# A change to a kernel

A Trainium2 kernel in raw Bass. Each change is traced through the code before it is run; then its result is given, and at the end why.

## The inputs

From the reference program:

~~~python
D_MODEL = 1024
BATCH = 1
SEQ = 256
DEPTH = 2
N_MIXERS = 2
N_SSM_LAYERS = (DEPTH + 1) // 2
N_ATTN_LAYERS = DEPTH // 2
SSM_WIDTH = D_MODEL
SSM_GROUP = 16
SSM_GROUPS = SSM_WIDTH // SSM_GROUP
SSM_STATE = 64
DT_MIN = 1e-3
DT_MAX = 1e-1
HEAD_DIM = 128
N_HEADS = D_MODEL // HEAD_DIM
ATTN_WIDTH = N_HEADS * HEAD_DIM
ROT_DIM = HEAD_DIM // 4
ROPE_THETA = 500000.0
MOBA_BLOCK = 256
MOBA_TOPK = 3
Q_CHUNK = 128
NORM_EPS = 1e-6
MLA_HEADS = 8
MLA_NOPE = 64
MLA_ROPE = 32
MLA_V = 64
MLA_Q_RANK = 256
MLA_KV_RANK = 128
Q_BLOCK = 128
CONV_CH = 512
CONV_WIDTH = 31
RET_HEADS = 4
RET_DK = 128
RET_DV = 256
RET_CHUNK = 128
FFN_HIDDEN = -(-8 * D_MODEL // (3 * 256)) * 256
N_BRANCH = 3
ROPE_BASE = 10000.0
EPS = 1e-6
IN_SPLITS = (MLA_Q_RANK, MLA_KV_RANK, MLA_ROPE, 2 * CONV_CH,
             RET_HEADS * RET_DK, RET_HEADS * RET_DK, RET_HEADS * RET_DV, RET_HEADS * RET_DV,
             N_BRANCH * D_MODEL)
_drawn_inputs = setup_inputs
def setup_inputs(seed=0):
    out = dict(first_inputs(seed))
    for name, value in second_inputs(seed + 1).items():
        if name != "x":
            out[name + "_2"] = value
    return out
def setup_inputs(seed=0):
    import zlib
    import numpy as np
    out = dict(_drawn_inputs(seed))
    spreads = {}
    factors = {'norm_g': 3.538,
     'ssm_a_re': 43.493,
     'ssm_b_glu': 8.0,
     'attn_q_gain': 8.0,
     'attn_k_gain': 8.0,
     'ln_ffn_post_2': 16.783,
     'mla_q_norm_2': 21.819,
     'mla_kv_norm_2': 8.0,
     'conv_ln_g_2': 22.512,
     'conv_ln_b_2': 23.856,
     'ret_gn_g_2': 27.552,
     'ln_mix_post_2': 8.0,
     'ln_ffn_pre_2': 3.658,
     'conv_b_dw_2': 8.0,
     'ret_decay_logits_2': 29.72}
    for name, (base, spread) in spreads.items():
        noise = np.random.default_rng([zlib.crc32(name.encode()), seed]).standard_normal(out[name].shape)
        drawn = base * np.exp(spread * noise) if base else spread * noise
        out[name] = __import__('jax').numpy.asarray(drawn.astype(out[name].dtype))
    for name, factor in factors.items():
        out[name] = (out[name] * factor).astype(out[name].dtype)
    return out
~~~

## The kernel

This version passes the check below. Parts that the changes do not touch are left out, as marked.

~~~python
import math
from contextlib import ExitStack
import numpy as np
import concourse.bass as bass
from concourse import mybir
F32 = mybir.dt.float32
F32R = mybir.dt.float32r
I32 = mybir.dt.int32
ALU = mybir.AluOpType
ACT = mybir.ActivationFunctionType
AX = mybir.AxisListType.X
P = 128
SEQ = 256
TT = SEQ // P
D = 1024
DT = D // P
EPS = 1e-6
GROUPS, GROUP, STATE = 64, 16, 64
SUB = 8
NSUB = SEQ // SUB
Q = GROUPS // 2
PARTS = 4
PQ = Q // PARTS
PCOLS = D // PARTS
JB = P // NSUB
GB = GROUPS // PARTS // JB
# ... lines 27 to 32 left out
CONV, TAPS = 512, 31
PAD = TAPS // 2
RH, RDK, RDV = 4, 128, 256
# ... lines 36 to 38 left out
R = 4
SLOT = 1024
WHOLE = 16
# ... lines 42 to 44 left out
        slots = [(k, min(2, ktiles - k)) for k in range(0, ktiles, 2)]
# ... lines 46 to 65 left out
    slot, off, table, slots = 0, 0, {}, []
    for c, (name, width, parts) in enumerate(chunks):
        table[name] = dict(index=c, width=width, first=slot, n=len(parts))
# ... lines 69 to 78 left out
C_ID, C_MASK = 0, 128
# ... lines 80 to 85 left out
N_CONST = C_INVM + ROPE // 2
# ... lines 87 to 108 left out
PI_IN = 3.1415925
# ... lines 110 to 113 left out
        self.n += 1
        return 1
# ... lines 116 to 122 stand in the diff
    ctx = ExitStack()
    with ctx:
        def sb(name, shape, dt=F32, scope=None):
            return (scope or ctx).enter_context(nc.sbuf_tensor(name, shape, dt))
        def sem(name):
            return ctx.enter_context(nc.semaphore(name))
        raw = sb("weights_raw", [P, R, SLOT])
        with ExitStack() as s0:
            c_alt = sb("c_mats_alt", [P, 4, PQ, SUB * GROUP], F32, s0)
            f0 = sb("hn_F", [P, DT, SEQ], F32, s0)
            bcq = sb("ssm_by_pair", [P, 4, Q, GROUP], F32, s0)
        w_hi = sb("weights_hi", [P, R, SLOT], F32R)
        w_lo = sb("weights_lo", [P, R, SLOT], F32R)
        const = sb("consts", [P, N_CONST])
        ident = const[:, C_ID:C_ID + P]
        xT = sb("x_T", [P, TT, D])
        hT = sb("h_T", [P, TT, D])
        gains = sb("gains", [P, 2, D])
        junk = sb("junk", [P, D])
        stat = sb("stat", [P, 256])
        minus_half = sb("minus_half", [P, 16])
# ... lines 144 to 150 left out
            toep = sb("toeplitz", [P, 2, SUB, PCOLS], F32, s0)
        f_hi = sb("act_F_hi", [P, DT, SEQ], F32R)
        f_lo = sb("act_F_lo", [P, DT, SEQ], F32R)
# ... lines 154 to 156 left out
            ab = sb("ssm_ab", [P, 2, Q], F32, s1)
# ... lines 158 to 164 left out
            b_mat = sb("b_mats", [P, 2, PQ, SUB * GROUP], F32, s1)
            c_mat = sb("c_mats", [P, 4, PQ, SUB * GROUP], F32, s1)
# ... lines 167 to 174 left out
            taps_sb = sb("taps", [P, 2 * P], F32, s1)
# ... lines 176 to 241 left out
        mixed_bank = [ctx.enter_context(nc.psum_tensor(f"mixed{i}", [P, 512], F32)) for i in range(2)]
        consts_in, ssm_in = sem("consts_in"), sem("ssm_in")
        x_in4 = [sem(f"x_in{k}") for k in range(DT // 2)]
        dt_in, places_in = sem("dt_in"), sem("places_in")
        col_rows_in, cols_turned, cols_copied = sem("col_rows_in"), sem("cols_turned"), sem("cols_copied")
        d_pattern_made = sem("d_pattern_made")
        pairs_ordered = sem("pairs_ordered")
        minus_powers_made = sem("minus_powers_made")
# ... lines 250 to 255 stand in the diff
        lo_made = sem("weights_lo_made")
        slot_used = sem("slots_used")
# ... lines 258 to 260 left out
        mixed = sem("mixed_ready")
        dt_exp = sem("dt_exp")
        norm_sums = sem("norm_sums")
        norm_roots = sem("norm_roots")
        rows_normed = sem("rows_normed")
        ssm_rates = sem("ssm_rates")
        ssm_mag = sem("ssm_mag")
# ... lines 268 to 270 left out
        sines = sem("sines")
        turn_base = sem("turn_base")
# ... lines 273 to 276 left out
        b_mats_made = sem("b_mats_made")
# ... lines 278 to 293 left out
        gelu_made = sem("gelu_made")
# ... lines 295 to 365 left out
        ssm_mats_in = sem("ssm_mats_in")
# ... lines 367 to 372 left out
        dve_steps = sem("dve_steps")
        pool_steps = sem("pool_steps")
# ... lines 375 to 377 left out
        mix_at, turn_at = {}, {}
        stat_cols = {}
        def stats_of(name, n):
            if name not in stat_cols:
                stat_cols[name] = (sum(k for _, k in stat_cols.values()), n)
            a = stat_cols[name][0]
            return stat[:, a:a + n]
# ... lines 385 to 416 left out
        def gain_row(eng, name):
            n = gain_no[name]
# ... lines 419 to 425 stand in the diff
                while state[0] < min(n, NS):
                    make(state[0])
                    state[0] += 1
# ... lines 429 to 435 stand in the diff
        def _(pe):
            pos = 0
            acc_user = [None, None]
            mix_user = [None, None]
            def whole_slot(s, par, first, last):
                pe.wait_ge(raw_in[pos % R], 16 * (pos // R + 1))
# ... lines 442 to 482 left out
            def run(n):
                nonlocal pos
                for _ in range(n):
                    s = slots[pos]
# ... lines 487 to 493 stand in the diff
                    else:
                        pe.wait_ge(lo_made, pos + 1 - WHOLE)
# ... lines 496 to 510 left out
                    i.then_inc(slot_used, 1)
                    acc_user[par] = s["chunk"]
                    pos += 1
            def mix(name, who, value):
                n = len(mix_at)
                mix_at[name] = (n, pos)
                if mix_user[n % 2]:
# ... lines 518 to 524 stand in the diff
                    nonlocal fed
                    while fed < upto:
                        fed += 1
# ... lines 528 to 535 stand in the diff
                        wait_turned(n - 1)
                    for t in range(TT):
                        who, value = ready(t, k)
                        pe.wait_ge(who, value)
                        for kk in range(min(2, ktiles - k)):
# ... lines 541 to 547 stand in the diff
                wait_turned(len(turn_at))
            def tiles_of(tensor):
                return lambda t, k: tensor[:, t, k * P:(k + 1) * P]
            pe.wait_ge(consts_in, 16)
# ... lines 552 to 566 stand in the diff
                for n in range(2):
                    a = n * P + (SUB - 1) * GROUP
                    i = pe.matmul(b[:, a:a + GROUP], ident, d_pat[:, 2 * qd + n, :], start=False, stop=True, skip_group_check=True)
                i.then_inc(mixed, 1)
                turned_b(qd, 0)
            def turned_b(qd, n):
# ... lines 573 to 576 left out
                i.then_inc(mixed, 1)
            def turned_taps_and_b(qd):
                pe.wait_ge(taps_out, qd + 1)
                b = mix(f"ssm{qd}.taps_T", taps_copied, qd + 1)
                for n in range(2):
                    i = pe.transpose(b[:, n * P:(n + 1) * P], taps_sb[:, n * P:(n + 1) * P], ident)
# ... lines 583 to 594 stand in the diff
                    pe.wait_ge(state_terms_read, qd)
# ... lines 596 to 605 stand in the diff
                i.then_inc(terms_made, 1)
            def own_steps(qd):
                pe.wait_ge(toeplitz_in, 16 * SUB * (qd + 1))
# ... lines 609 to 616 stand in the diff
                                  start=(g < 2), stop=False, skip_group_check=True)
            def states_part(qd):
# ... lines 619 to 626 stand in the diff
                            i = pe.matmul(o, st[rowsel, qd % 2, n // 2, q, :], cm[rowsel, n, q, :], start=False,
# ... lines 628 to 662 stand in the diff
            run(15)
# ... lines 664 to 786 left out
        def _(sp):
            def load_u(qd):
                sp.wait_ge(u_stored[qd // 2], 16 * TT)
                if qd > 1:
                    sp.wait_ge(u_ordered, qd - 1)
                sp.dma_start(u_sub[:, qd % 2, :, :],
                             u_scr[JB * qd:JB * (qd + 1)].rearrange("j (k m) d -> (j k) m d", m=SUB)).then_inc(u_sub_in[qd % 2], 16)
            def toeplitz(qd):
                sp.wait_ge(taps_copied, qd + 1)
                sp.wait_ge(toeplitz_zero, 1)
                if qd > 1:
                    sp.wait_ge(y_ready, 2 * qd - 2)
                taps = taps_T[:, :, :, :].rearrange("p q e c -> p (q e c)")
                for s in range(SUB):
                    sp.dma_start(toep[0:GROUP * (s + 1), qd % 2, s, :], taps[GROUP * (SUB - 1 - s):P, :]).then_inc(toeplitz_in, 16)
            def y_to_rows(qd):
                sp.wait_ge(gelu_made, qd + 1)
                sp.dma_start(y_scr[JB * qd:JB * (qd + 1)].rearrange("j (k l) d -> (j k) l d", l=SUB), y_sub[:, :, :]).then_inc(y_stored, 16)
                sp.wait_ge(y_stored, 16 * (qd + 1))
                cols = slice(qd * PCOLS, (qd + 1) * PCOLS)
# ... lines 807 to 825 stand in the diff
                if s in ssm_steps:
                    ssm_steps[s]()
                if s >= R + WHOLE:
                    sp.wait_ge(lo_made, s - R + 1 - WHOLE)
                elif s >= R:
                    sp.wait_ge(slot_used, s - R + 1)
                src = stream[d["off"]:d["off"] + P * n].rearrange("(p n) -> p n", p=P)
                sp.dma_start(raw[:, s % R, 0:n], src).then_inc(raw_in[s % R], 16)
# ... lines 834 to 838 left out
        def _(act):
            pos = 0
# ... lines 841 to 848 left out
            splits = splitter(make_hi)
# ... lines 850 to 854 left out
            def run(n):
                nonlocal pos
                for name, end in chunks_ending(pos, pos + n):
                    splits(end + R - 1)
                    evac(name)
                pos += n
            def turn_hi(name, dst, ktiles, scale=1.0, k0=0, begin=0, ahead=R - 1):
                for k in range(begin, ktiles, 2):
                    n, p = turn_at[f"{name}.{k // 2}"]
                    splits(p + ahead)
                    act.wait_ge(turned, n + 1)
                    nk = min(2, ktiles - k)
                    act.activation(dst[:, k0 + k:k0 + k + nk, :], turned_bank[n % 2][:, 0:nk * SEQ].rearrange("p (k t) -> p k t", t=SEQ),
                                   ACT.Copy, scale=scale).then_inc(turned_hi, 1)
# ... lines 869 to 880 left out
            def evac(name):
# ... lines 882 to 893 left out
                for t, b in enumerate(banks_of(act, name)):
# ... lines 895 to 938 left out
                    elif kind == "ffn." and t == 0:
                        n = HT // 2 * l + i
                        if n >= 2:
                            act.wait_ge(ffn_hid, n - 1)
# ... lines 943 to 948 stand in the diff
            act.activation(pdt[:, :], pdt[:, :], ACT.Exp).then_inc(dt_exp, 1)
            act.wait_ge(ssm_rates, 1)
            act.activation(par[:, 2, :], par[:, 0, :], ACT.Exp).then_inc(ssm_mag, 1)
            def gained(k):
                n = turn_at[f"hn.{k // 2}"][0]
                act.wait_ge(turned, n + 1)
                for kk in range(2):
# ... lines 956 to 978 stand in the diff
            def pair_c(qd):
                if qd > 0:
                    act.wait_ge(mixed, mix_at[f"ssm{qd - 1}.taps"][0] + 1)
# ... lines 982 to 986 left out
            def mixed_of(name):
                n = mix_at[name][0]
                act.wait_ge(mixed, n + 1)
                return mixed_bank[n % 2]
# ... lines 991 to 996 left out
            def taps(qd):
                b = mixed_of(f"ssm{qd}.taps")
                act.activation(taps_sb[:, :], b[:, 0:2 * P], ACT.Copy).then_inc(taps_out, 1)
                turned_b(qd, 0)
            def turned_taps_and_b(qd):
                b = mixed_of(f"ssm{qd}.taps_T")
                if qd > 0:
                    act.wait_ge(toeplitz_in, 16 * SUB * qd)
                act.activation(taps_T[:, :, :, :].rearrange("p q e c -> p (q e c)"), b[:, 0:2 * P], ACT.Copy).then_inc(taps_copied, 1)
                for n in range(1, 4):
                    turned_b(qd, n)
            def order_u(qd):
                act.wait_ge(u_sub_in[qd % 2], 16 * (qd // 2 + 1))
                if qd > 0:
                    act.wait_ge(mixed, mix_at[f"ssm{qd - 1}.u"][0] + 1)
                act.activation(u_by_group[:, :, :, :], u_sub[:, qd % 2, :, :].rearrange("p m (g c) -> p g m c", c=GROUP), ACT.Copy).then_inc(u_ordered, 1)
            def group_u(qd):
                b = mixed_of(f"ssm{qd}.u")
                if qd > 1:
                    act.wait_ge(y_ready, 2 * qd - 2)
                act.activation(u_group_F[:, qd % 2, :, :], b[:, :].rearrange("p (g k) -> p g k", k=P), ACT.Copy).then_inc(u_groups_copied, 1)
            def gelu_square(qd):
                if qd > 0:
                    act.wait_ge(gelu_made, qd)
                for e in range(2):
                    act.wait_ge(y_ready, 2 * qd + e + 1)
                    x = act.activation(gel[:, e, :], turned_bank[e][:, 0:2 * P], ACT.Square, scale=math.sqrt(0.044715))
                x.then_inc(y_squared, 1)
# ... lines 1025 to 1046 stand in the diff
            pair_c(3)
            group_u(2)
# ... lines 1049 to 1066 stand in the diff
            act.wait_ge(angles, 2)
            n = RDK + ROPE
            flat = scan_w[:, :, :, :].rearrange("p a q k -> p (a q k)")
            act.activation(flat[:, 2 * n:4 * n], flat[:, 2 * n:4 * n], ACT.Sin).then_inc(sines, 1)
# ... lines 1071 to 1074 left out
            def heads(tag, n_heads, dk, qk, probs, probs_t, stt, base, masked, spare, per_gap):
# ... lines 1076 to 1080 left out
                for i in range(n_heads + 1):
# ... lines 1082 to 1089 left out
                    if i < n_heads:
                        b = take(f"{tag}.s{i}")
                        act.wait_ge(max_found, base + i + 1)
                        for t in range(TT):
                            src, col, scale = ((a_s[:, i % 2, t, :], t, 1.0) if masked else
# ... lines 1095 to 1167 left out
        def _(dve):
# ... lines 1169 to 1185 left out
            def run(n):
                nonlocal pos
                for name, end in chunks_ending(pos, pos + n):
                    splits(end + R - 1)
                    evac(name)
                pos += n
            def turn_lo(name, hi, lo, ktiles, scale=1.0, k0=0, begin=0, ahead=R - 1):
                for k in range(begin, ktiles, 2):
                    n, p = turn_at[f"{name}.{k // 2}"]
                    splits(p + ahead)
                    dve.wait_ge(turned_hi, n + 1)
                    nk = min(2, ktiles - k)
                    dve.scalar_tensor_tensor(out=lo[:, k0 + k:k0 + k + nk, :].rearrange("p k t -> p (k t)"),
                                             in0=turned_bank[n % 2][:, 0:nk * SEQ], scalar=scale,
                                             in1=hi[:, k0 + k:k0 + k + nk, :].rearrange("p k t -> p (k t)").bitcast(F32),
                                             op0=ALU.mult, op1=ALU.subtract).then_inc(turned_lo, 1)
            def stt(o, a, s, b, op0=ALU.mult, op1=ALU.mult):
                return dve.scalar_tensor_tensor(out=o, in0=a, scalar=s, in1=b, op0=op0, op1=op1)
            def tt(o, a, b, op):
                return dve.tensor_tensor(o, a, b, op)
            def ts(o, a, s1_, s2_, op0, op1=None):
                return dve.tensor_scalar(o, a, s1_, s2_, op0, op1) if op1 else dve.tensor_scalar(o, a, s1_, s2_, op0)
            def cmul(o_r, o_i, a_r, a_i, b_r, b_i, w):
                tt(w[0], a_r, b_r, ALU.mult).then_inc(dve_steps, count())
                tt(w[1], a_i, b_i, ALU.mult).then_inc(dve_steps, count())
                tt(w[2], a_r, b_i, ALU.mult).then_inc(dve_steps, count())
                tt(w[3], a_i, b_r, ALU.mult).then_inc(dve_steps, count())
                dve.wait_ge(dve_steps, count.n)
                tt(o_r, w[0], w[1], ALU.subtract).then_inc(dve_steps, count())
                tt(o_i, w[2], w[3], ALU.add).then_inc(dve_steps, count())
                dve.wait_ge(dve_steps, count.n)
# ... lines 1217 to 1355 left out
            dve.wait_ge(sines, 1)
            dve.wait_ge(ssm_mag, 1)
            dve.wait_ge(dve_steps, count.n)
            c_, sn_, mag = par[:, 3, :], par[:, 4, :], par[:, 2, :]
# ... lines 1360 to 1371 stand in the diff
                by = [pw[:, c, k:k + 1, :].broadcast_to([P, n, Q]) for c in range(2)]
                cmul(pw[:, 0, k + 1:k + 1 + n, :], pw[:, 1, k + 1:k + 1 + n, :], *by,
# ... lines 1374 to 1378 left out
            for o, a, b, op in ((f_r, lr, li, ALU.add), (f_i, li, lr, ALU.subtract)):
# ... lines 1380 to 1382 left out
                tt(t1, t1, t2, op).then_inc(dve_steps, count())
                dve.wait_ge(dve_steps, count.n)
# ... lines 1385 to 1392 stand in the diff
                dve.tensor_copy(pwb[:, :, m, :], pf[:, :, SUB - 1 - m, :]).then_inc(dve_steps, count())
            dve.wait_ge(dve_steps, count.n)
            def c_mats(qd):
# ... lines 1396 to 1398 left out
                dve.wait_ge(pairs_ordered, 2)
# ... lines 1400 to 1408 left out
                tt(o[3], mi, cr, ALU.mult).then_inc(c_mats_made, 1)
# ... lines 1410 to 1415 stand in the diff
                pr, pi = (pwb[:, c, :, q0:q0 + PQ].rearrange("p m q -> p q m").unsqueeze(3).broadcast_to([P, PQ, SUB, GROUP]) for c in range(2))
                br, bi = (bcq[:, c, q0:q0 + PQ, :].unsqueeze(2).broadcast_to([P, PQ, SUB, GROUP]) for c in range(2))
# ... lines 1418 to 1431 left out
            def last_turns():
# ... lines 1433 to 1435 left out
                b_r, b_i = (ev[:, c, :].unsqueeze(2).broadcast_to([P, Q, n]) for c in range(2))
                w0, w1 = (junk[:, k * Q * n:(k + 1) * Q * n].rearrange("p (q k) -> p q k", k=n) for k in range(2))
                for o, x, y, op in ((0, b_r, b_i, ALU.subtract), (1, b_i, b_r, ALU.add)):
# ... lines 1439 to 1445 stand in the diff
                    i = tt(turn[:, o, :, n:2 * n], w0, w1, op)
# ... lines 1447 to 1489 left out
            def gelu_product(qd):
# ... lines 1491 to 1493 left out
                for g in range(GB):
                    half = slice((g // 2) * P, (g // 2 + 1) * P)
                    x = stt(y_sub[:, :, g * GROUP:(g + 1) * GROUP], gel[:, g % 2, half].rearrange("p (l c) -> p l c", c=GROUP), 1.0,
                            turned_bank[g % 2][:, half].rearrange("p (l c) -> p l c", c=GROUP), ALU.add)
                    if g < GB - 1:
# ... lines 1499 to 1533 stand in the diff
            for t in range(TT):
                stt(yT[:, t, :], zT[:, t, :], a[:, 2 + t:3 + t], yT[:, t, :]).then_inc(dve_steps, count())
# ... lines 1536 to 1542 left out
            def qk_norm_rope(i):
                a = stats_of(f"qk{i}", 16)
                dst = (qT, kT)[i // 2]
                part = slice((i % 2) * 512, (i % 2 + 1) * 512)
                for t in range(TT):
                    dve.wait_ge(squares_made, 2 * i + t + 1)
# ... lines 1549 to 1555 stand in the diff
                for t in range(TT):
                    for h in range(4):
# ... lines 1558 to 1564 stand in the diff
                    dve.wait_ge(attn_qk_roped, 2 * i)
# ... lines 1566 to 1577 left out
            def heads(tag, n_heads, dv, stt_, base, masked, scale_out, spare, per_gap, extra):
# ... lines 1579 to 1583 left out
                for i in range(n_heads + 1):
                    gap()
                    if i < n_heads:
# ... lines 1587 to 1589 left out
                        if masked:
                            src = a_s[:, i % 2, :, :]
# ... lines 1592 to 1820 left out
        def _(pool):
            count = Count()
            def tt(o, a, b, op):
                return pool.tensor_tensor(o, a, b, op)
            def load_gain(n):
                if n >= 4:
                    pool.wait_ge(GAINS[n - 2][1], GAINS[n - 2][2])
                pool.dma_start(gains[:, n % 2, :], rows[n, :].partition_broadcast(P)).then_inc(gain_in[n % 2], 16)
            def roots(o, sums, size, done):
                width = o.shape[1]
                pool.tensor_scalar(o, sums, 1.0 / size, EPS, ALU.mult, ALU.add).then_inc(pool_steps, count())
                pool.wait_ge(pool_steps, count.n)
                tt(o, o, minus_half[:, 0:width], ALU.pow).then_inc(done, 1)
            def roots_of_norm(no):
                a = stats_of(NORMS[no], 4)
# ... lines 1836 to 1857 stand in the diff
            while 2 * n < NSUB:
# ... lines 1859 to 1871 stand in the diff
                    tt(w0[:, :, 0:1].rearrange("p q k -> p (q k)"), v[:, 0, :], v[:, 1, :], ALU.mult).then_inc(pool_steps, count())
                    pool.wait_ge(pool_steps, count.n)
                    tt(v[:, 0, :], v[:, 2, :], v[:, 3, :], ALU.subtract).then_inc(pool_steps, count())
                    pool.tensor_scalar(v[:, 1, :], w0[:, :, 0:1].rearrange("p q k -> p (q k)"), 2.0, None, ALU.mult).then_inc(pool_steps, count())
                    pool.wait_ge(pool_steps, count.n)
                n *= 2
            pool.memset(ev[:, 3, 0:1], 0.0).then_inc(turns_half, 1)
# ... lines 1879 to 1943 left out
    table, slots, total = weight_plan()
# ... lines 1945 to 1970 left out
    parts, block, last = [], None, None
# ... lines 1972 to 1975 left out
        rows = block[s["k"] * P:(s["k"] + s["nk"]) * P]
# ... lines 1977 to 1981 left out
        rows = [a["norm_g"][0], a["ssm_d"][0], a["ssm_b_glu"][0], a["norm_g"][1]]
# ... lines 1983 to 2015 left out
~~~

## The check

Each version is built for the chip and then run in the instruction-level simulator with its race detector on. The run must end, and the outputs must be finite and agree with the reference within bounds. A version can fail by a data race, a semaphore race, a deadlock, NaN or inf, wrong values, a read of memory that it has not written, or a refusal by the build. The simulator fills memory that was never written with NaN and refuses most reads of bytes that still belong to an earlier tile. The race detector takes semaphore waits and drains, with what follows from them, as order. Queue order serves between TensorE's matmuls and transposes, except in the row-tile case below; on another engine it does not order a compute instruction's write after an earlier compute instruction's read, whatever the distance. It also counts as data races, when nothing orders them, two engines on one PSUM bank and 32-partition quadrant, reads included; two matmuls from different row tiles of one tiling mode into one bank and quadrant; and two Pool instructions in which different Q7 cores both read or both write the same 16 partitions, the cores being counted from each operand's start partition. A wait on an engine's compute instruction covers its earlier compute instructions. Most reads of SBUF or PSUM bytes last written under another tensor's name are refused, padding included.

## Change 1, to the kernel above

~~~diff
--- before.py
+++ after.py
@@ -116,7 +116,11 @@
 def build(nc, stream, consts, x_in, ssm_ab, ssm_ldt, ssm_bc, rows, qk_gain, positions, decay, conv_p, lat_gain, out):
     table, slots, _ = weight_plan()
     NS = len(slots)
-    for c in table.values():
+    a, b = table["glu.0"]["first"], table["glu.1"]["first"]
+    slots[a:a + DT] = [slots[n] for n in (a, a + 1, b, b + 1, a + 2, b + 2, a + 3, b + 3)]
+    for name, c in table.items():
+        at = [n for n, x in enumerate(slots) if x["chunk"] == name]
+        c["start"], c["end"] = at[0], at[-1] + 1
         c["par"] = 0 if WHOLE // 2 <= c["first"] < WHOLE else c["index"] % 2
     u_scr = nc.dram_tensor("u_scratch", [PARTS * JB, SEQ, GB * GROUP], F32, kind="Internal").ap()
     y_scr = nc.dram_tensor("y_scratch", [PARTS * JB, SEQ, GB * GROUP], F32, kind="Internal").ap()
@@ -250,6 +254,7 @@
         turns_half = sem("turns_half")
         terms_made = sem("terms_made")
         y_squared = sem("y_squared")
+        y_hi_made, y_lo_made = sem("y_hi_made"), sem("y_lo_made")
         y_landed = [sem(f"y_landed{k}") for k in range(PARTS)]
         raw_in = [sem(f"weights_in{i}") for i in range(R)]
         hi_made = sem("weights_hi_made")
@@ -419,7 +424,7 @@
             eng.wait_ge(gain_in[n % 2], 16 * (n // 2))
             return gains[:, n % 2, :]
         def chunks_ending(a, b):
-            return [(n, c["first"] + c["n"]) for n, c in table.items() if a < c["first"] + c["n"] <= b]
+            return [(n, c["end"]) for n, c in table.items() if a < c["end"] <= b]
         def splitter(make):
             state = [0]
             def upto(n):
@@ -429,7 +434,7 @@
             return upto
         def banks_of(eng, name):
             c = table[name]
-            eng.wait_ge(slot_used, c["first"] + c["n"])
+            eng.wait_ge(slot_used, c["end"])
             return [acc[c["par"]][t][:, 0:c["width"]] for t in range(TT)]
         block = ctx.enter_context(nc.Block())
         @block.tensor
@@ -487,7 +492,7 @@
                     c = table[s["chunk"]]
                     par, w = c["par"], s["width"]
                     hi, lo, k0 = f_tiles(s["chunk"])
-                    first, last = pos == c["first"], pos == c["first"] + c["n"] - 1
+                    first, last = pos == c["start"], pos == c["end"] - 1
                     wide = ".ffn." in s["chunk"]
                     if pos < WHOLE:
                         i = whole_slot(s, par, first, last)
@@ -518,7 +523,7 @@
                     pe.wait_ge(mix_user[n % 2][0], mix_user[n % 2][1])
                 mix_user[n % 2] = (who, value)
                 return mixed_bank[n % 2]
-            def turn(name, ktiles, src, ready, feeds=False, late=None):
+            def turn(name, ktiles, src, ready, feeds=False, behind=1):
                 start = len(turn_at)
                 fed = start
                 def feed(upto):
@@ -528,8 +533,6 @@
                         wait_turned(fed)
                         run(1)
                 for k in range(0, ktiles, 2):
-                    if k == late:
-                        feed(len(turn_at))
                     n = len(turn_at)
                     turn_at[f"{name}.{k // 2}"] = (n, pos)
                     if n >= 2:
@@ -541,7 +544,7 @@
                             i = pe.transpose(turned_bank[n % 2][:, kk * SEQ + t * P:kk * SEQ + (t + 1) * P], src(t, k + kk), ident)
                     i.then_inc(turned, 1)
                     if feeds:
-                        feed(n - 1)
+                        feed(n - behind)
                 if feeds:
                     feed(len(turn_at))
             def split_made():
@@ -552,15 +555,14 @@
             pe.wait_ge(col_rows_in, 32)
             pe.transpose(mixed_bank[0][:, 0:2 * DT], col_rows[:, :], const[0:2 * DT, C_ID:C_ID + 2 * DT]).then_inc(cols_turned, 1)
             mix_user[0] = (cols_copied, 1)
-            turn("hn", DT, tiles_of(xT), lambda t, k: (x_in4[k // 2], 16), True)
-            run(4)
+            turn("hn", DT, tiles_of(xT), lambda t, k: (x_in4[k // 2], 16), True, 0)
             def taps(qd):
                 pe.wait_ge(b_mats_made, qd + 1)
                 pe.wait_ge(c_paired, 2 * (qd + 1))
                 b = mix(f"ssm{qd}.taps", taps_out, qd + 1)
-                for q in range(PQ):
-                    o = b[32 * (q % 4):32 * (q % 4) + 32, (q // 4) * P:(q // 4 + 1) * P]
-                    for c in range(2):
+                for c in range(2):
+                    for q in range(PQ):
+                        o = b[32 * (q % 4):32 * (q % 4) + 32, (q // 4) * P:(q // 4 + 1) * P]
                         pe.matmul(o, c_pair[:, c, q, :, :].rearrange("p e c -> p (e c)"), b_mat[:, c, q, :],
                                   start=(c == 0 and q < 4), stop=False, skip_group_check=True)
                 pe.wait_ge(d_pattern_made, 1)
@@ -583,12 +585,13 @@
                 i.then_inc(mixed, 1)
                 for n in range(1, 4):
                     turned_b(qd, n)
-            def state_terms(qd):
+            def turned_u(qd):
                 pe.wait_ge(u_ordered, qd + 1)
                 b = mix(f"ssm{qd}.u", u_groups_copied, qd + 1)
                 for g in range(GB):
                     i = pe.transpose(b[:, g * P:(g + 1) * P], u_by_group[:, g, :, :].rearrange("p m c -> p (m c)"), ident)
                 i.then_inc(mixed, 1)
+            def state_terms(qd):
                 pe.wait_ge(b_T_copied, 4 * (qd + 1))
                 pe.wait_ge(u_groups_copied, qd + 1)
                 if qd > 0:
@@ -596,10 +599,10 @@
                 else:
                     pe.wait_ge(u_copied, 2 * TT)
                 b = acc[1][1]
-                for j in range(JB):
-                    for g in range(GB):
-                        q, e = 2 * j + g // 2, g % 2
-                        for c in range(2):
+                for c in range(2):
+                    for j in range(JB):
+                        for g in range(GB):
+                            q, e = 2 * j + g // 2, g % 2
                             i = pe.matmul(b[64 * e:64 * e + 64, (c * PQ + q) * NSUB:(c * PQ + q + 1) * NSUB],
                                           b_mat_T[:, c, q, 64 * e:64 * e + 64], u_group_F[:, qd % 2, g, j * NSUB:(j + 1) * NSUB],
                                           start=True, stop=True, skip_group_check=True)
@@ -609,8 +612,8 @@
                 pe.wait_ge(u_groups_copied, qd + 1)
                 if qd > 0:
                     pe.wait_ge(gelu_made, qd)
-                for j in range(JB):
-                    for g in range(GB):
+                for g in range(GB):
+                    for j in range(JB):
                         col = (GB * j + g) * GROUP
                         o = turned_bank[g % 2][32 * j:32 * j + 32, (g // 2) * P:(g // 2 + 1) * P]
                         pe.matmul(o, u_group_F[:, qd % 2, g, j * NSUB:(j + 1) * NSUB], toep[:, qd % 2, :, col:col + GROUP],
@@ -619,8 +622,8 @@
                 pe.wait_ge(states_made, qd + 1)
                 pe.wait_ge(c_mats_made, qd + 1)
                 cm = (c_alt, c_mat)[qd % 2]
-                for q in range(PQ):
-                    for n in range(4):
+                for n in range(4):
+                    for q in (0, 2, 4, 6, 1, 3, 5, 7):
                         for e in range(2):
                             o = turned_bank[e][32 * (q // 2):32 * (q // 2) + 32, (q % 2) * P:(q % 2 + 1) * P]
                             rowsel = slice(64 * e, 64 * e + 64)
@@ -628,35 +631,65 @@
                                           stop=(n == 3), skip_group_check=True)
                             if q == PQ - 1 and n == 3:
                                 i.then_inc(y_ready, 1)
+            def turned_y(part):
+                for t in range(TT):
+                    pe.wait_ge(y_landed[part], 16 * TT)
+                b = mix(f"y{part}", y_lo_made, part + 1)
+                for t in range(TT):
+                    for kk in range(2):
+                        i = pe.transpose(b[:, kk * SEQ + t * P:kk * SEQ + (t + 1) * P],
+                                         yT[:, t, (2 * part + kk) * P:(2 * part + kk + 1) * P], ident)
+                i.then_inc(mixed, 1)
+            def glu_slot(part):
+                pe.wait_ge(y_lo_made, part + 1)
+                run(1)
+            run(2)
             taps(0)
             run(1)
             turned_taps_and_b(0)
+            run(1)
+            turned_u(0)
+            run(1)
             state_terms(0)
             run(1)
+            own_steps(0)
+            run(1)
+            states_part(0)
             taps(1)
+            turned_taps_and_b(1)
+            turned_u(1)
             run(1)
-            turned_taps_and_b(1)
-            own_steps(0)
-            states_part(0)
             state_terms(1)
-            run(3)
             taps(2)
+            turned_taps_and_b(2)
+            turned_u(2)
             run(1)
-            turned_taps_and_b(2)
             state_terms(2)
             own_steps(1)
             states_part(1)
             run(1)
             taps(3)
             turned_taps_and_b(3)
+            turned_u(3)
+            run(1)
             state_terms(3)
             own_steps(2)
             states_part(2)
             own_steps(3)
+            turned_y(0)
+            turned_y(1)
+            run(1)
             states_part(3)
-            pe.wait_ge(gelu_made, PARTS)
-            turn("y", DT, tiles_of(yT), lambda t, k: (y_landed[k // 2], 16 * TT), True, DT - 2)
-            run(4)
+            glu_slot(0)
+            glu_slot(1)
+            turned_y(2)
+            glu_slot(0)
+            glu_slot(1)
+            glu_slot(2)
+            glu_slot(2)
+            turned_y(3)
+            glu_slot(3)
+            glu_slot(3)
             turn("yg", DT, tiles_of(yT), lambda t, k: (glu_rows, 2 * (k // 4) + t + 1), True)
             run(4)
             turn("h1", DT, tiles_of(hT), lambda t, k: (rows_normed, t + 1), True)
@@ -807,19 +840,17 @@
                 for t in range(TT):
                     sp.dma_start(yT[:, t, cols].rearrange("p (j d) -> p j d", j=JB),
                                  y_scr[JB * qd:JB * (qd + 1), t * P:(t + 1) * P, :].rearrange("j p d -> p j d")).then_inc(y_landed[qd], 16)
-            ssm_steps = {8: lambda: (load_u(0), load_u(1)), 12: lambda: load_u(2), 13: lambda: toeplitz(0), 15: lambda: toeplitz(1),
-                         16: lambda: load_u(3), 18: lambda: y_to_rows(0), 19: lambda: toeplitz(2),
-                         20: lambda: (y_to_rows(1), toeplitz(3), y_to_rows(2), y_to_rows(3))}
-            sp.dma_start(ab[:, :, :], ssm_ab).then_inc(ssm_in, 16)
-            sp.dma_start(const[:, C_ID:C_ID + P], consts[:, C_ID:C_ID + P]).then_inc(consts_in, 16)
-            for n in range(2):
-                sp.dma_start(col_rows[n * DT:(n + 1) * DT, :], rows[n, :].rearrange("(k p) -> k p", p=P)).then_inc(col_rows_in, 16)
+            ssm_steps = {9: lambda: (load_u(0), load_u(1)), 11: lambda: toeplitz(0), 13: lambda: (load_u(2), load_u(3)),
+                         15: lambda: toeplitz(1), 16: lambda: (y_to_rows(0), toeplitz(2)),
+                         19: lambda: (toeplitz(3), y_to_rows(1), y_to_rows(2)), 21: lambda: y_to_rows(3)}
             for s, d in enumerate(slots):
                 n = d["nk"] * d["width"]
                 if s < DT // 2:
                     cols = slice(s * 2 * P, (s + 1) * 2 * P)
                     sp.dma_start(xT[:, :, cols], x_in[:, :, cols]).then_inc(x_in4[s], 16)
-                if s == DT // 2:
+                if s == 0:
+                    sp.dma_start(const[:, C_ID:C_ID + P], consts[:, C_ID:C_ID + P]).then_inc(consts_in, 16)
+                if s == 2:
                     sp.dma_start(bc[:, :, :, :], ssm_bc).then_inc(ssm_mats_in, 16)
                 if s == DT // 2 + 2:
                     sp.dma_start(const[:, C_MASK:C_INVR], consts[:, C_MASK:C_INVR]).then_inc(tables_in, 16)
@@ -943,6 +974,7 @@
                         act.activation(ffn_t[:, i % 2, :], b, ACT.Tanh, scale=0.5).then_inc(ffn_tanh, 1)
             for e in range(2):
                 act.dma_start(pdt[64 * e:64 * e + 64, :], ssm_ldt[e, :].partition_broadcast(STATE)).then_inc(dt_in, 16)
+            act.dma_start(ab[:, :, :], ssm_ab).then_inc(ssm_in, 16)
             act.dma_start(const[:, C_INVR:], consts[:, C_INVR:]).then_inc(rates_in, 16)
             act.dma_start(posi[:, :], positions).then_inc(places_in, 16)
             act.wait_ge(dt_in, 32)
@@ -956,23 +988,26 @@
                     x = act.activation(f0[:, k + kk, :], turned_bank[n % 2][:, kk * SEQ:(kk + 1) * SEQ], ACT.Copy,
                                        scale=cols_F[:, k + kk:k + kk + 1])
                 x.then_inc(turned_hi, 1)
+            def by_pair(c):
+                act.wait_ge(ssm_mats_in, 16)
+                for n in range(2):
+                    x = act.activation(bcq[:, 2 * c + n, :, :], bc[:, 2 * c + n, :, :].rearrange("p c q -> p q c"), ACT.Copy,
+                                       scale=-1.0 if c and n else 1.0)
+                x.then_inc(pairs_ordered, 1)
             act.wait_ge(cols_copied, 1)
             gained(0)
-            gained(2)
             act.wait_ge(angles, 1)
             act.activation(par[:, 3:5, :].rearrange("p a q -> p (a q)"), ang_w[:, 2 * Q:4 * Q], ACT.Sin).then_inc(sines, 1)
+            gained(2)
+            by_pair(0)
             gained(4)
+            by_pair(1)
+            gained(6)
             for k in range(DT // 2):
                 act.wait_ge(x_in4[k], 16)
             a = stats_of("hn", 6)
             for t in range(TT):
                 squares(xT[:, t, :], a[:, t:t + 1], norm_sums, t + 1)
-            gained(6)
-            act.wait_ge(ssm_mats_in, 16)
-            for n in range(4):
-                x = act.activation(bcq[:, n, :, :], bc[:, n, :, :].rearrange("p c q -> p q c"), ACT.Copy, scale=-1.0 if n == 3 else 1.0)
-                if n % 2:
-                    x.then_inc(pairs_ordered, 1)
             act.wait_ge(powers_made, 1)
             act.activation(minus_pi[:, :, :], pw[:, 1, 1:SUB + 1, :], ACT.Copy, scale=-1.0).then_inc(minus_powers_made, 1)
             run(4)
@@ -1025,22 +1060,26 @@
             def gelu_tanh(qd):
                 act.wait_ge(gelu_in, qd + 1)
                 act.activation(gel[:, :, :], gel[:, :, :], ACT.Tanh, scale=math.sqrt(2.0 / math.pi)).then_inc(gelu_tanh_made, 1)
+            def y_hi(part):
+                b = mixed_of(f"y{part}")
+                act.activation(f_hi[:, 2 * part:2 * part + 2, :], b.rearrange("p (k t) -> p k t", t=SEQ), ACT.Copy,
+                               scale=0.5).then_inc(y_hi_made, 1)
             act.wait_ge(c_pairs_zero, 1)
             pair_c(0)
+            taps(0)
             order_u(0)
+            turned_taps_and_b(0)
+            group_u(0)
             run(4)
-            taps(0)
-            turned_taps_and_b(0)
+            order_u(1)
             pair_c(1)
-            group_u(0)
-            order_u(1)
+            gelu_square(0)
             taps(1)
             turned_taps_and_b(1)
             pair_c(2)
-            gelu_square(0)
             group_u(1)
+            gelu_tanh(0)
             order_u(2)
-            gelu_tanh(0)
             evac("ssm_in.2")
             taps(2)
             turned_taps_and_b(2)
@@ -1049,18 +1088,23 @@
             order_u(3)
             gelu_square(1)
             gelu_tanh(1)
-            evac("ssm_in.3")
-            pos = WHOLE
             taps(3)
             turned_taps_and_b(3)
             group_u(3)
             gelu_square(2)
             gelu_tanh(2)
+            y_hi(0)
+            y_hi(1)
+            pos = WHOLE
             act.wait_ge(y_ready, 2 * (PARTS - 1))
-            splits(WHOLE + R - 1)
+            splits(WHOLE + 2)
+            evac("ssm_in.3")
             gelu_square(3)
             gelu_tanh(3)
-            turn_hi("y", f_hi, DT, 0.5)
+            splits(WHOLE + R - 1)
+            y_hi(2)
+            splits(WHOLE + R + 2)
+            y_hi(3)
             run(8)
             turn_hi("yg", f_hi, DT, 0.125)
             run(4)
@@ -1360,12 +1404,7 @@
             tt(pw[:, 0, 1, :], mag, c_, ALU.mult).then_inc(dve_steps, count())
             tt(pw[:, 1, 1, :], mag, sn_, ALU.mult).then_inc(dve_steps, count())
             w4 = [par[:, k, :] for k in (16, 17, 18, 19)]
-            for k in range(3):
-                src = (c_, sn_) if k == 0 else (par[:, 14, :], par[:, 15, :])
-                cmul(par[:, 14, :], par[:, 15, :], *src, *src, w4)
-                tt(par[:, 13, :], *((mag, mag) if k == 0 else (par[:, 13, :], par[:, 13, :])), ALU.mult).then_inc(dve_steps, count())
-                dve.wait_ge(dve_steps, count.n)
-            dve.tensor_copy(par[:, 12, :], par[:, 13, :]).then_inc(turn_base, 1)
+            dve.wait_ge(dve_steps, count.n)
             wide = gelu_w[:, :, :].rearrange("p t n -> p (t n)").rearrange("p (a t q) -> p a t q", a=4, q=Q)
             cmul(pw[:, 0, 2, :], pw[:, 1, 2, :], pw[:, 0, 1, :], pw[:, 1, 1, :], pw[:, 0, 1, :], pw[:, 1, 1, :], w4)
             for k, n in ((2, 2), (4, 4)):
@@ -1385,8 +1424,7 @@
                 tt(o, t1, rden, ALU.mult).then_inc(dve_steps, count())
                 dve.wait_ge(dve_steps, count.n)
             by = [f.unsqueeze(1).broadcast_to([P, SUB, Q]) for f in (f_r, f_i)]
-            w4 = [junk[:, n * SUB * Q:(n + 1) * SUB * Q].rearrange("p (m q) -> p m q", q=Q) for n in range(4)]
-            dve.wait_ge(norm_sums, TT)
+            w4 = [c_mat[:, 2, 2 * n:2 * n + 2, :].rearrange("p a b -> p (a b)").rearrange("p (m q) -> p m q", q=Q) for n in range(4)]
             pf = fpw[:, :, :, :]
             cmul(pf[:, 0], pf[:, 1], pw[:, 0, 0:SUB, :], pw[:, 1, 0:SUB, :], *by, w4)
             for m in range(SUB):
@@ -1410,6 +1448,8 @@
             def b_mats(qd):
                 if qd > 0:
                     dve.wait_ge(mixed, mix_at[f"ssm{qd - 1}.bt3"][0] + 1)
+                else:
+                    dve.wait_ge(norm_sums, TT)
                 q0 = PQ * qd
                 dve.wait_ge(pairs_ordered, 1)
                 tmp = junk[:, :].rearrange("p (q m c) -> p q m c", m=SUB, c=GROUP)
@@ -1439,7 +1479,7 @@
                     if o:
                         dve.wait_ge(dve_steps, count.n)
                     else:
-                        dve.wait_ge(b_mats_made, 2)
+                        dve.wait_ge(b_mats_made, 1)
                     tt(w0, a_r, x, ALU.mult).then_inc(dve_steps, count())
                     tt(w1, a_i, y, ALU.mult).then_inc(dve_steps, count())
                     dve.wait_ge(dve_steps, count.n)
@@ -1499,35 +1539,45 @@
                         x.then_inc(dve_steps, count())
                     else:
                         x.then_inc(gelu_made, 1)
+            def y_lo(part):
+                b = mixed_bank[mix_at[f"y{part}"][0] % 2]
+                dve.wait_ge(y_hi_made, part + 1)
+                two = slice(2 * part, 2 * part + 2)
+                stt(f_lo[:, two, :].rearrange("p k t -> p (k t)"), b[:, :], 0.5,
+                    f_hi[:, two, :].rearrange("p k t -> p (k t)").bitcast(F32), ALU.mult, ALU.subtract).then_inc(y_lo_made, 1)
             b_mats(0)
             c_mats(0)
-            b_mats(1)
+            c_mats(1)
             last_turns()
             scan_states(0)
-            c_mats(1)
+            b_mats(1)
+            c_mats(2)
             gelu_sum(0)
+            b_mats(2)
             evac("ssm_in.2")
-            b_mats(2)
             gelu_product(0)
             scan_states(1)
-            c_mats(2)
+            b_mats(3)
             gelu_sum(1)
-            b_mats(3)
+            c_mats(3)
             gelu_product(1)
             scan_states(2)
-            c_mats(3)
             gelu_sum(2)
-            evac("ssm_in.3")
             gelu_product(2)
             scan_states(3)
+            evac("ssm_in.3")
             pos = WHOLE
+            y_lo(0)
             dve.wait_ge(slot_used, WHOLE)
             dve.wait_ge(c_paired, 2 * PARTS)
-            splits(WHOLE + 2)
+            splits(WHOLE + 1)
             gelu_sum(3)
+            y_lo(1)
             gelu_product(3)
-            splits(WHOLE + R - 1)
-            turn_lo("y", f_hi, f_lo, DT, 0.5)
+            splits(WHOLE + 3)
+            y_lo(2)
+            splits(WHOLE + R + 1)
+            y_lo(3)
             for k in range(PARTS):
                 dve.wait_ge(y_landed[k], 16 * TT)
             a = stats_of("hn", 6)
@@ -1549,7 +1599,7 @@
                     dve.tensor_reduce(a[:, 4 * t:4 * t + 4], sq[:, t, :].rearrange("p (h d) -> p h d", d=HD), AX, ALU.add).then_inc(squares_summed, 1)
                 c = table[f"attn_in.{i}"]
                 if i < 3:
-                    splits(c["first"] + c["n"] + R)
+                    splits(c["end"] + R)
                 dve.wait_ge(qk_roots, i + 1)
                 dve.wait_ge(qk_gain_in, 32)
                 v = [dst[:, t, part].rearrange("p (h d) -> p h d", d=HD) for t in range(TT)]
@@ -1558,7 +1608,7 @@
                         n = 8 + 4 * t + h
                         stt(v[t][:, h, :], v[t][:, h, :], a[:, n:n + 1], qkg[:, i // 2, :]).then_inc(dve_steps, count())
                 if i < 3:
-                    splits(c["first"] + c["n"] + R + 1)
+                    splits(c["end"] + R + 1)
                 dve.wait_ge(dve_steps, count.n)
                 half = ROT // 2
                 if i > 0:
@@ -1836,22 +1886,27 @@
                 for t in range(TT):
                     pool.wait_ge(norm_sums, 2 * no + t + 1)
                     roots(a[:, 2 + t:3 + t], a[:, t:t + 1], D, norm_roots)
+            for n in range(2):
+                pool.dma_start(col_rows[n * DT:(n + 1) * DT, :], rows[n, :].rearrange("(k p) -> k p", p=P)).then_inc(col_rows_in, 16)
             pool.memset(toep[:, :, :, :], 0.0).then_inc(toeplitz_zero, 1)
             pool.wait_ge(minus_half_set, 1)
-            a = stats_of("hn", 6)
-            for t in range(TT):
-                pool.wait_ge(norm_sums, t + 1)
-                pool.tensor_scalar(a[:, 2 + t:3 + t], a[:, t:t + 1], 1.0 / D, EPS, ALU.mult, ALU.add).then_inc(pool_steps, count())
-                pool.wait_ge(pool_steps, count.n)
-                tt(a[:, 2 + t:3 + t], a[:, 2 + t:3 + t], minus_half[:, 0:1], ALU.pow).then_inc(pool_steps, count())
-                pool.wait_ge(pool_steps, count.n)
-                pool.tensor_scalar(a[:, 4 + t:5 + t], a[:, 2 + t:3 + t], 0.5, None, ALU.mult).then_inc(norm_roots, 1)
-            u8, v = par[:, 14:16, :], ev
-            pool.wait_ge(turn_base, 1)
+            v = ev
             pool.memset(turn[:, 0, :, 0:1], 1.0).then_inc(pool_steps, count())
             pool.memset(turn[:, 1, :, 0:1], 0.0).then_inc(pool_steps, count())
-            pool.tensor_copy(v[:, 0:2, :], u8).then_inc(pool_steps, count())
-            pool.tensor_copy(rho[:, :, :], par[:, 12, :].unsqueeze(2).broadcast_to([P, Q, NSUB])).then_inc(pool_steps, count())
+            pool.wait_ge(ssm_mag, 1)
+            pool.wait_ge(sines, 1)
+            for k in range(3):
+                c_, sn_ = (v[:, 0, :], v[:, 1, :]) if k else (par[:, 3, :], par[:, 4, :])
+                mag = par[:, 13 if k else 2, :]
+                tt(v[:, 2, :], c_, c_, ALU.mult).then_inc(pool_steps, count())
+                tt(v[:, 3, :], sn_, sn_, ALU.mult).then_inc(pool_steps, count())
+                tt(par[:, 14, :], c_, sn_, ALU.mult).then_inc(pool_steps, count())
+                tt(par[:, 13, :], mag, mag, ALU.mult).then_inc(pool_steps, count())
+                pool.wait_ge(pool_steps, count.n)
+                tt(v[:, 0, :], v[:, 2, :], v[:, 3, :], ALU.subtract).then_inc(pool_steps, count())
+                pool.tensor_scalar(v[:, 1, :], par[:, 14, :], 2.0, None, ALU.mult).then_inc(pool_steps, count())
+                pool.wait_ge(pool_steps, count.n)
+            pool.tensor_copy(rho[:, :, :], par[:, 13, :].unsqueeze(2).broadcast_to([P, Q, NSUB])).then_inc(pool_steps, count())
             pool.wait_ge(pool_steps, count.n)
             pool.memset(rho[:, :, 0:1], 0.0).then_inc(pool_steps, count())
             n = 1
@@ -1859,13 +1914,22 @@
                 a_r, a_i = (turn[:, c, :, 0:n] for c in range(2))
                 b_r, b_i = (v[:, c, :].unsqueeze(2).broadcast_to([P, Q, n]) for c in range(2))
                 w0, w1 = (x[:, 0:Q * n].rearrange("p (q k) -> p q k", k=n) for x in (
-                    c_mat[:, 0, :, :].rearrange("p q n -> p (q n)"), c_mat[:, 1, :, :].rearrange("p q n -> p (q n)")))
+gel[:, 0, :], gel[:, 1, :]))
                 for o, x, y, op in ((0, b_r, b_i, ALU.subtract), (1, b_i, b_r, ALU.add)):
                     tt(w0, a_r, x, ALU.mult).then_inc(pool_steps, count())
                     tt(w1, a_i, y, ALU.mult).then_inc(pool_steps, count())
                     pool.wait_ge(pool_steps, count.n)
                     tt(turn[:, o, :, n:2 * n], w0, w1, op).then_inc(pool_steps, count())
                     pool.wait_ge(pool_steps, count.n)
+                if n == 2:
+                    a = stats_of("hn", 6)
+                    for t in range(TT):
+                        pool.wait_ge(norm_sums, t + 1)
+                        pool.tensor_scalar(a[:, 2 + t:3 + t], a[:, t:t + 1], 1.0 / D, EPS, ALU.mult, ALU.add).then_inc(pool_steps, count())
+                        pool.wait_ge(pool_steps, count.n)
+                        tt(a[:, 2 + t:3 + t], a[:, 2 + t:3 + t], minus_half[:, 0:1], ALU.pow).then_inc(pool_steps, count())
+                        pool.wait_ge(pool_steps, count.n)
+                        pool.tensor_scalar(a[:, 4 + t:5 + t], a[:, 2 + t:3 + t], 0.5, None, ALU.mult).then_inc(norm_roots, 1)
                 if 2 * n < NSUB:
                     tt(v[:, 2, :], v[:, 0, :], v[:, 0, :], ALU.mult).then_inc(pool_steps, count())
                     tt(v[:, 3, :], v[:, 1, :], v[:, 1, :], ALU.mult).then_inc(pool_steps, count())
~~~

### Trace

**1. Hunks in order.**
- `build`: slots 16-23 become glu.0/glu.1 interleaved (a0 a1 b0 b1 a2 b2 a3 b3). `start`/`end` are added.
- Semaphores `y_hi_made` and `y_lo_made` are new.
- `chunks_ending`, `banks_of` and `first`/`last` use the new fields.
- `turn` loses `late` and gains `behind`.
- PE matmul loops are reordered in `taps`, `state_terms`, `own_steps` and `states_part`. `turned_u`, `turned_y` and `glu_slot` are added, and the PE schedule is rewritten.
- SP: the `ssm_steps` slots move, and the `ab` and `col_rows` loads move to ACT and Pool.
- ACT: `by_pair`, `y_hi` and a new order.
- DVE: the power loop is removed, scratch moves to `c_mat[:, 2]`, the `norm_sums` wait moves into `b_mats(0)`, and `y_lo` and a new split schedule are added.
- Pool: it now squares the turn itself in `ev` and `par` 13/14, with scratch in `gel`. The norm roots move into the `n == 2` trip.

**2. Slot order.** a=16, b=20. The list is 16,17,20,21,18,22,19,23 by old index. Thus new 16=a0, 17=a1, 18=b0, 19=b1, 20=a2, 21=b2, 22=a3, 23=b3. glu.0 has start 16, end 23; glu.1 has start 18, end 24. Each slot carries its own `off`, so SP still reads the matching weights.

**3. PE slot count.** `turn("hn", ..., True, 0)`: n=0 feeds nothing, and n=1,2,3 feed one each. The closing `feed(4)` feeds the last, so slots 0-3 run. Then `run(2)` gives 4,5, and single runs give 6,7,8,9,10,11,12,13,14. After `turned_y(1)` comes 15. Eight `glu_slot` calls take 16-23. The total agrees with the old one.

**4. Accumulation flags.** Does moving `c` outermost in `taps` break a group? `start=(c == 0 and q < 4)` clears each quadrant once, at c=0. q≥4 uses other columns with clear bits and overwrites. No start follows within the quadrant, so the partial sums survive. In `states_part` the order ends at q=7, n=3, so `y_ready` still comes last, twice.

**5. Pool scratch.** Is `gel[:, 0, :]` wide enough? `gelu_square` fills it from `0:2 * P`, 256 columns. The loop runs n=1,2,4,8, and Q*n at n=8 is 256, which fits. ACT writes `gel` only after `y_ready`, which needs the scan and hence the turns. The DVE scratch `c_mat[:, 2, 2n:2n+2]` holds 256 = SUB*Q. The declarations of `gel` and of some neighbours are left out.

**6. Overlays.** `c_alt` (16 KiB) lies under `w_hi`; `f0` and `bcq` (8 KiB each) lie under `w_lo`. ACT writes `w_hi` after `act.wait_ge(y_ready, 2 * (PARTS - 1))`, so `states_part(2)` has read `c_alt`. DVE writes w_lo slot 0 after `slot_used` 16, with `f0` consumed. Slot 18, over `bcq`, is made after `gelu_sum(3)`, which follows `states_part(3)`. `toep` may lie under `f_hi`/`f_lo`. PE issues `turned_y(0)` after `own_steps(3)`, and the wait in `y_hi` on `mixed` covers that read.

**7. SP progress.** Step 19 needs s=18 passed, which waits `slot_used` 15 (slot 14, run before `state_terms(3)`). `toeplitz(3)` needs `y_ready` 4. `y_to_rows(1)` and `y_to_rows(2)` need `gelu_made` 2 and 3. None depends on slot 15, so `turned_y(1)` can complete. s=20 waits `lo_made` 1. s=21 first waits `gelu_made` 4, then `lo_made` 2.

**8. Mixed banks.** Seven mixes per part give 28, so y0..y3 take banks 0,1,0,1. y2 waits `y_lo_made` 1 and y3 waits 2. DVE reads after `y_hi_made`, so ACT and DVE do not meet on the bank.

**9. First glu slots.** Slot 16 waits `lo_made` 1, from DVE `splits(WHOLE + 1)`, which makes index 16. Slot 17 waits `lo_made` 2 and `y_lo_made` 2. DVE reaches `y_lo(1)` after `gelu_sum(3)`, then `splits(WHOLE + 3)` makes 17 and 18. ACT `splits(WHOLE + R - 1)` supplies hi 18. This moves on, and PE reaches `turned_y(2)`.

**10. Middle glu slots.** `y_hi(2)` runs, then `y_lo(2)`. ACT `splits(WHOLE + R + 2)` is upto(22): hi for 19, 20, 21. DVE `splits(WHOLE + R + 1)` is upto(21). The loop `while state[0] < min(n, NS)` makes indices below n, so lo for 19 and 20. Starting at WHOLE, DVE has then made 16-20, and `lo_made` is 5.

**11. Is 5 enough for the PE order?** After `turned_y(2)` PE issues `glu_slot(0)` (18), `glu_slot(1)` (19), `glu_slot(2)` (20), `glu_slot(2)` (21), and only then `turned_y(3)`. Slot 21 executes `pe.wait_ge(lo_made, pos + 1 - WHOLE)`, that is 6. DVE's next instruction after upto(21) is `y_lo(3)`, with `dve.wait_ge(y_hi_made, part + 1)` = 4. ACT's fourth `y_hi` waits for mix y3, incremented by `turned_y(3)` on PE, behind slot 21. The cycle is PE slot 21 → DVE lo 21 → `y_lo(3)` → ACT `y_hi(3)` → PE `turned_y(3)` → slot 21. It closes on every schedule.

**12. Could another increment break it?** The body of the lo maker is left out. The printed counts (`lo_made` at `s - R + 1 - WHOLE` and `pos + 1 - WHOLE`) fix one per slot from WHOLE. The DVE splitter is the one that `turn_lo` calls too. The previous `turn_lo` used `splits(p + R - 1)`, always at least p. Here `turned_y(3)` stands at pos 22, so at least upto(22) is required; ACT gives 22 and DVE gives 21. Raw slot 21 is no obstacle, since SP s=21 waits only `gelu_made` 4, the row transfers and `lo_made` 2.

**13. Remaining places.** `turn("yg")` loses the explicit `gelu_made` wait, but `y_landed[3]` implies it. `y_lo(3)` would be followed by the later splits, which are never reached.

**14. Weighing.** No certain race is found in the printed lines. The slot 21 cycle is certain if lo weights come one per slot from DVE, as the counts say. The forecast is that the kernel stops with PE at `lo_made` 6, DVE at `y_hi_made` 4 and ACT at mix y3.

Verdict before the run: it deadlocks (chance of passing: 7 in 100).

### Result

The version deadlocked.

~~~text
DeadlockException: Deadlock detected!
simulate(): machine quiescent with 31 timeline(s) still parked — deadlock:
  core 0 I-11255: parked on SemWait { wait: SyncWait { sync_type: semaphore, id: 117, ant_name: Some("y_hi_made"), wait_mode: sem_ge_imm, wait_value: Some(4), wait_reg: None }, receive_overhead_ns: 7 }
  core 0 I-14210: parked on SemWait { wait: SyncWait { sync_type: semaphore, id: 167, ant_name: Some("glu_biased"), wait_mode: sem_ge_imm, wait_value: Some(4), wait_reg: None }, receive_overhead_ns: 8 }
  core 0 I-8126: parked on SemWait { wait: SyncWait { sync_type: semaphore, id: 128, ant_name: Some("weights_lo_made"), wait_mode: sem_ge_imm, wait_value: Some(6), wait_reg: None }, receive_overhead_ns: 0 }
  core 0 I-9058: parked on SemWait { wait: SyncWait { sync_type: semaphore, id: 133, ant_name: Some("mixed_ready"), wait_mode: sem_ge_imm, wait_value: Some(32), wait_reg: None }, receive_overhead_ns: 8 }
  core 0 I-952: parked on SemWait { wait: SyncWait { sync_type: semaphore, id: 128, ant_name: Some("weights_lo_made"), wait_mode: sem_ge_imm, wait_value: Some(6), wait_reg: None }, receive_overhead_ns: 29 }
[cut]
~~~

## Trying a fix

Step 11 found this fault: the message's `weights_lo_made` 6 is PE's slot 21, `y_hi_made` 4 is DVE's `y_lo(3)`, `mixed_ready` 32 is ACT's `y_hi(3)`. DVE must make lo 21 before `y_lo(3)`, as ACT makes hi 21. The list is cut.

~~~diff
--- before.py
+++ after.py
@@ -1577,5 +1577,5 @@
             splits(WHOLE + 3)
             y_lo(2)
-            splits(WHOLE + R + 1)
+            splits(WHOLE + R + 2)
             y_lo(3)
             for k in range(PARTS):
~~~

Upto(22) raises `lo_made` to 6 before `y_lo(3)`, so slot 21 and `turned_y(3)` can run. Raw and hi 21 need only earlier work, and the ring place likely needs slot 17, which runs before `turned_y(2)`. Slots 22 and 23 rest on later splits, likely `run(8)` in left-out DVE lines. A race or stall after this point may have been hidden, but none is found in the printed lines. Chance of passing: 72 in 100.

The patched version passed the check.

The run confirms that the cycle is gone and that no second fault stood behind it in this check; the patched version was not run on a chip. The patch cures the fault: DVE makes lo slot 21 ahead of `y_lo(3)`, and no part of the change is given up. The forecast's ring place for slot 21 and its `run(8)` for slots 22 and 23 rest on left-out lines. The message lists `weights_lo_made` 6 twice and names no engine; the printed code has PE wait for that count at slot 21 and SP at s=25. The printed lines show no other place to mend.

## Why change 1 failed

The deciding rule comes from the code: no engine may wait for a result whose producer stands, in another engine's queue, behind work that the waiting engine has still to supply. The program itself holds the cycle, so a chip would hang too (not run). The earlier kernel was protected by `splits(p + ahead)` in `turn_lo`, tied to PE's recorded position.

The trace in hindsight. The forecast was right, by the true cause. Steps 10 and 11 decided it, and both recount correctly.

Step 12 inferred one increment per slot from a maker whose body is left out; the first result agrees with it. That result does not settle the overlay reading in step 6; the patched version's pass supports it in the simulator only.

To carry over. Before each wait of an engine, check that it has already supplied all work that stands in front of the awaited result's producer, also where the wait leads there through a third engine. For hand-written split counts in place of `splits(p + ahead)`, this means that the exclusive bound covers every slot PE consumes before the transpose to which the wait leads back.
